# A change to a kernel

A Trainium2 kernel in raw Bass. Each change is traced through the code before it is run; then its result is given, and at the end why.

## The inputs

From the reference program:

~~~python
D_MODEL = 1024
BATCH = 1
SEQ = 128
DEPTH = 1
DEC_BATCH = 1
DEC_SEQ = 1024
PAST_LEN = 256
GRID_W = 64
GLA_HEADS = 4
GLA_DV = (D_MODEL // 2) // GLA_HEADS
GLA_DK = GLA_DV // 2
GLA_GATE_RANK = 16
GLA_GATE_NORM = 16.0
GLA_CHUNK = 64
HEAD_DIM = 64
ATT_HEADS = (D_MODEL // 2) // HEAD_DIM
KV_HEADS = ATT_HEADS // 4
Q_BLOCK = 128
ROPE_THETA = 10000.0
ROPE_AXIS_PAIRS = HEAD_DIM // 4
N_EXPERTS = 32
TOP_K = 4
EXPERT_FF = D_MODEL
SWIGLU_LIMIT = 7.0
SWIGLU_ALPHA = 1.702
RMS_EPS = 1e-6
SPLIT_SIZES = (GLA_HEADS * GLA_DK, GLA_HEADS * GLA_DK, GLA_HEADS * GLA_DV, GLA_HEADS * GLA_DV,
               GLA_GATE_RANK, GLA_GATE_RANK,
               ATT_HEADS * HEAD_DIM, KV_HEADS * HEAD_DIM, KV_HEADS * HEAD_DIM)
D_IN = sum(SPLIT_SIZES)
D_MIX = GLA_HEADS * GLA_DV + ATT_HEADS * HEAD_DIM
kernel_name = "hybrid_gla_gqa_moe_diffusion_step"
~~~

The reference program's inputs, by name, type and shape:

~~~text
x_prompt: float32 [1, 128, 1024]
x_sample: float32 [1, 1024, 1024]
c: float32 [1, 1024]
cache_k: float32 [1, 1, 256, 2, 64]
cache_v: float32 [1, 1, 256, 2, 64]
state_gla_fwd: float32 [1, 1, 4, 64, 128]
state_gla_bwd: float32 [1, 1, 4, 64, 128]
c_ctx: float32 [1024]
w_ada: float32 [1, 1024, 6144]
b_ada: float32 [1, 6144]
norm_mix: float32 [1, 1024]
w_in: float32 [1, 1024, 2336]
w_gate_f: float32 [1, 16, 256]
b_gate_f: float32 [1, 256]
w_gate_b: float32 [1, 16, 256]
b_gate_b: float32 [1, 256]
gla_norm: float32 [1, 128]
q_norm: float32 [1, 64]
k_norm: float32 [1, 64]
w_out: float32 [1, 1024, 1024]
norm_ffn: float32 [1, 1024]
w_router: float32 [1, 1024, 32]
b_router: float32 [1, 32]
w_gu: float32 [1, 32, 1024, 2048]
b_gu: float32 [1, 32, 2048]
w_down: float32 [1, 32, 1024, 1024]
b_down: float32 [1, 32, 1024]
final_norm: float32 [1024]
~~~

## The kernel

This version passes the check below. Parts that the changes do not touch are left out, as marked.

~~~python
import concourse.bass as bass
from concourse import mybir
from contextlib import ExitStack, contextmanager
P = 128
class Chain:
    def __init__(self, eng, sem):
        self.eng, self.sem, self.base, self.n = eng, sem, 0, 0
    def start(self, base=0):
        self.base, self.n = base, 0
    def link(self, ins):
        ins.then_inc(self.sem, 1)
        self.n += 1
        self.eng.wait_ge(self.sem, self.base + self.n)
def trunk_kernel(nc, t_in, t_out):
    F32, I32, U32 = mybir.dt.float32, mybir.dt.int32, mybir.dt.uint32
    ALU, ACT, AX = mybir.AluOpType, mybir.ActivationFunctionType, mybir.AxisListType
    ds = bass.ds
    DM = t_in["x_sample"].shape[2]
    KT = DM // P
    NS = t_in["x_sample"].shape[1] // P
    NT = NS + 1
    TOK = NT * P
    DIN = t_in["w_in"].shape[2]
    HD = t_in["q_norm"].shape[1]
    NH, GH, DV = 8, 4, P
    NKV = t_in["cache_k"].shape[3]
    NC = t_in["cache_k"].shape[2] // P
# ... lines 28 to 30 left out
    FF = t_in["w_down"].shape[2]
    EPS = 1e-6
    H = 512
    KEYS = (NS + NC) * P
# ... lines 35 to 43 left out
    BF = mybir.dt.bfloat16
# ... lines 45 to 58 left out
    def spread(row, n=P):
        return row.rearrange("(o n) -> o n", o=1).broadcast_to([n, row.shape[0]])
    ctx = ExitStack()
    with ctx:
        W = 53200
        AR = ctx.enter_context(nc.sbuf_tensor("arena", [P, W], F32))
        PS = ctx.enter_context(nc.psum_tensor("psum", [P, 8 * H], F32))
        sems = {}
        def sem(name):
            if name not in sems:
                sems[name] = nc.alloc_semaphore(name=name)
            return sems[name]
# ... lines 71 to 83 left out
        def ar(at, n, rows=P, r0=0):
            assert at + n <= W
            return AR[r0:r0 + rows, at:at + n]
        def r3(ap, a):
            return ap.rearrange("p (a b) -> p a b", a=a)
        qkT = r3(ar(0, 4 * TOK), 4)
        v_all = r3(ar(4608, NT * H), NT)
        ga_all = r3(ar(9216, NT * H), NT)
        qaT = r3(ar(13824, 4 * TOK), 4)
        kaT = ar(18432, TOK + NC * P)
        va = r3(ar(19840, (NT + NC) * P), NT + NC)
# ... lines 95 to 114 left out
        def sm(n, rows=P):
# ... lines 116 to 118 left out
        to = [52736]
        def kept(n, rows=P):
            to[0] += n
            return ar(to[0] - n, n, rows)
        ident = kept(P)
# ... lines 124 to 134 left out
        D = ar(22400, 4 * TOK).rearrange("p (d q t) -> p d q t", d=2, q=2)
        RING_B = [r3(ar(27008 + 4096 * i, 4096), KT) for i in range(3)]
        ab = [ar(41088 + TOK * i, TOK) for i in range(2)]
        lg = [ar(43392 + TOK * i, TOK) for i in range(2)]
        pre = ar(45696, TOK)
        keep = ar(46848, TOK)
# ... lines 141 to 147 left out
        S = r3(ar(36224, H), 4)
        St = r3(ar(36736, H), 4)
        seen = ar(37248, H).bitcast(I32)
        Sb = ar(27008, NT * 2 * H).rearrange("p (g u h c) -> p g u h c", g=NT, u=4, h=2)
        eq = ar(41088, H)
        ekc = ar(41600, H)
        qf = ar(42112, H)
        kfc = ar(42624, H)
# ... lines 156 to 170 stand in the diff
        h2T = ar(46592, DM)
        junkE = ar(47616, H).bitcast(mybir.dt.bfloat16)
        w_rt = r3(ar(48128, KT * NE), KT)
        zeros = ar(49984, DM)
        h2s = ar(6144, DM).bitcast(BF)
        spares = r3(ar(51072, TOPK * NE), TOPK)
        raw = [ar(at, 2048) for at in [13824 + 2048 * i for i in range(6)] + [5632 + 2048 * i for i in range(4)] + [50688]]
# ... lines 178 to 185 left out
        ys = [ar(DM * i, DM) for i in range(2)]
        xf = [ar(2 * DM + DM * i, DM) for i in range(2)]
        mG = [ar(4 * DM, DM), ar(5 * DM, DM)]
        fn = ar(6 * DM, DM)
        yf = [ar(7 * DM + DM * i, DM) for i in range(2)]
# ... lines 191 to 197 left out
        mx, nmx, rs, rrs = sm(8), sm(8), sm(8), sm(8)
# ... lines 199 to 211 left out
        def bank(b, n=H, off=0):
            return PS[:, b * H + off:b * H + off + n]
        def bc(ap, n):
            p_, a_ = ap.shape
            return ap.unsqueeze(2).broadcast_to([p_, a_, n])
        def wait(eng, sem_, value):
            eng.wait_ge(sem_, value)
            if not isinstance(value, int):
                eng.wait_ge(sem("ident_in"), 16)
        def settle(eng, steps):
            eng.sem_inc(sem(steps), 1)
        with stage("const_set norms_in pads_out modc_in modl_in w_in_in x_in0 x_in1 rope_in1") as block:
            @block.sync
            def _(sp):
                sp.dma_start(crow[0:KT, :], t_in["c"][0].rearrange("(j p) -> j p", p=P)).then_inc(sem("cond_in"), 16)
                sp.dma_start(crow[KT:2 * KT, :], t_in["c_ctx"].rearrange("(j p) -> j p", p=P)).then_inc(sem("cond_in"), 16)
                sp.dma_start(ident, t_in["ident"]).then_inc(sem("ident_in"), 16)
# ... lines 229 to 242 left out
            def _(act):
# ... lines 244 to 248 left out
                act.dma_start(nw[:, 0:HD], spread(t_in["q_norm"][0])).then_inc(sem("norms_in"), 16)
                act.dma_start(nw[:, HD:2 * HD], spread(t_in["k_norm"][0])).then_inc(sem("norms_in"), 16)
# ... lines 251 to 257 left out
                nc.scalar.activation(sgc, bank(7, 2 * KT), ACT.Sigmoid).then_inc(sem("cond_sig"), 1)
# ... lines 259 to 266 left out
            def _(pool):
# ... lines 268 to 274 left out
                nc.gpsimd.tensor_copy(identb, ident).then_inc(sem("const_set"), 1)
                pool.wait_ge(sem("braw_in"), 32)
                for i in range(3):
# ... lines 278 to 282 left out
                    if i < 2:
                        pool.wait_ge(sem("bias_part"), i + 1)
                        nc.gpsimd.tensor_tensor(braw, braw, bparts[i], ALU.subtract).then_inc(sem("bias_rest"), 1)
            @block.vector
            def _(dve):
                dve.wait_ge(sem("cond_sig"), 1)
                nc.vector.tensor_tensor(scT, bank(7, 2 * KT), sgc, ALU.mult).then_inc(sem("scT_ready"), 1)
                dve.wait_ge(sem("brow_in"), 32)
                own = Chain(dve, sem("own_a0"))
                for n in range(4):
                    piece = mrow[:, n * H:(n + 1) * H]
                    dve.wait_ge(sem("ada1_made"), n + 1)
                    add = nc.vector.tensor_tensor(piece, bank(n)[0:2, :], brow[:, n * H:(n + 1) * H], ALU.add)
                    if n < 2:
                        add.then_inc(sem("mod1_ready"), 1)
                    else:
                        own.link(add)
                        nc.vector.scalar_tensor_tensor(piece, piece, 1.0, nrow[:, (n - 2) * H:(n - 1) * H],
                                                       ALU.add, ALU.mult).then_inc(sem("mod1_ready"), 1)
            @block.tensor
            def _(pe):
                pe.wait_ge(sem("cond_in"), 32)
                pe.wait_ge(sem("ident_in"), 16)
                nc.tensor.transpose(bank(7, 2 * KT), crow, ident[0:2 * KT, 0:2 * KT]).then_inc(sem("condT_made"), 1)
# ... lines 307 to 494 left out
        with stage("pads_out state_in vecs_ready seen_in") as block:
# ... lines 496 to 546 left out
            def _(dve):
# ... lines 548 to 576 left out
                def ada(n):
                    to = mrow2[n % 2]
# ... lines 579 to 582 left out
                    add = nc.vector.tensor_tensor(to, bank(6 + n % 2)[0:2, :], brow2[n % 2], ALU.add)
                    if n in (4, 5):
                        own.link(add)
                        dve.wait_ge(sem("nrow2_in"), 32)
                        add = nc.vector.scalar_tensor_tensor(to, to, 1.0, nrow2[n % 2], ALU.add, ALU.mult)
# ... lines 588 to 617 left out
        with stage("pads_out seen_in") as block:
# ... lines 619 to 644 left out
            def _(pool):
# ... lines 646 to 649 left out
                with pool.Fori(0, NS) as i:
                    wait(pool, sem("stepped"), i)
                    for d, g in enumerate((i + 1, NS - i)):
                        for half in range(2):
                            rows = slice(64 * half, 64 * half + 64)
# ... lines 655 to 660 left out
            def _(dve):
                own = Chain(dve, sem("own_b2"))
                dve.wait_ge(sem("vecs_ready"), 1)
                def decay_keys(g):
                    wait(dve, sem("ek_made"), g + 1)
                    wait(dve, sem("kf_transposed"), g)
                    nc.vector.tensor_tensor(r4(kf), kT_tile(g), r4(ek), ALU.mult).then_inc(sem("kf_made"), 1)
                def keep_sums(g):
                    wait(dve, sem("sums_made"), g + 1)
                    for half in range(2):
                        rows = slice(64 * half, 64 * half + 64)
# ... lines 672 to 696 left out
            def _(pe):
                def turn(g):
                    wait(pe, sem("kf_made"), g + 1)
                    wait(pe, sem("kTM_made"), g)
                    for u in range(4):
                        last = nc.tensor.transpose(bank(0, P, u * P), kf[:, u * P:(u + 1) * P], ident)
                    last.then_inc(sem("kf_transposed"), 1)
                def add(g):
# ... lines 705 to 717 left out
        with stage("pads_out") as block:
            @block.scalar
            def _(act):
                def grow(g):
                    wait(act, sem("qk_decayed"), g)
                    nc.scalar.activation(r4(eq), D_tile(g), ACT.Exp, scale=1.0 / 16).then_inc(sem("eq_made"), 1)
                    nc.scalar.activation(r4(ekc), D_tile(g), ACT.Exp, scale=-1.0 / 16).then_inc(sem("ekc_made"), 1)
# ... lines 725 to 743 left out
            def _(dve):
                own = Chain(dve, sem("own_c"))
                dve.wait_ge(sem("sc_cleared"), 2)
                dve.wait_ge(sem("seen_in"), 16)
                def decay(g):
# ... lines 749 to 753 left out
                    nc.vector.tensor_tensor(r4(kfc), kT_tile(g), r4(ekc), ALU.mult).then_inc(sem("qk_decayed"), 1)
# ... lines 755 to 759 left out
                def gated(g):
                    own.start(g)
                    wait(dve, sem("o_squared"), g + 1)
                    nc.vector.tensor_reduce(so4, r3(osq, GH), AX.X, ALU.add).then_inc(sem("osq_read"), 1)
                    wait(dve, sem("osq_read"), g + 1)
                    nc.vector.tensor_scalar(vo4, so4, 1.0 / DV, EPS, ALU.mult, ALU.add).then_inc(sem("o_mean"), 1)
# ... lines 766 to 770 left out
                    nc.vector.tensor_tensor(gg, on, gg, ALU.mult).then_inc(sem("gla_done"), 1)
# ... lines 772 to 779 left out
            def _(pe):
                def score(g):
                    wait(pe, sem("qk_decayed"), g + 1)
                    wait(pe, sem("gla_masked"), g * 2)
                    for half in range(2):
                        rows = slice(64 * half, 64 * half + 64)
                        for u in range(4):
                            last = nc.tensor.matmul(bank(half, P, u * P), kfc[rows, u * P:(u + 1) * P], qf[rows, u * P:(u + 1) * P],
                                                    start=True, stop=True)
                    last.then_inc(sem("gla_scored"), 1)
                def mix(g):
                    wait(pe, sem("gla_done"), g)
                    wait(pe, sem("gla_masked"), g * 2 + 2)
                    for q in range(2):
                        out = bank(2 + q, 2 * P)
                        for d in range(2):
                            u = 2 * d + q
                            nc.tensor.matmul(out, qf[:, u * P:(u + 1) * P],
                                             Sb[:, ds(g, 1), u, :, :].rearrange("p o h c -> p (o h c)"), start=(d == 0), stop=False)
                        for half in range(2):
                            h = 2 * q + half
                            for d in range(2):
                                u = 2 * d + q
                                last = nc.tensor.matmul(bank(2 + q, P, half * P), sc[half][:, u * P:(u + 1) * P],
                                                        v_all[:, ds(g, 1), h * DV:(h + 1) * DV].rearrange("p o c -> p (o c)"),
                                                        start=False, stop=(half == 1 and d == 1))
                    last.then_inc(sem("gla_made"), 1)
                score(0)
                with pe.Fori(0, NT - 1) as g:
                    mix(g)
                    score(g + 1)
# ... lines 811 to 818 stand in the diff
                for a in range(NC):
                    sp.dma_start(kc[:, a, :], t_in["cache_k"][0, 0, a * P:(a + 1) * P].rearrange("s h d -> s (h d)")).then_inc(sem("cache_in"), 16)
                    sp.dma_start(va[:, NT + a, :], t_in["cache_v"][0, 0, a * P:(a + 1) * P].rearrange("s h d -> s (h d)")).then_inc(sem("cache_in"), 16)
# ... lines 822 to 955 stand in the diff
            j0 = c % 4 * 2
            if c < 8:
                lo = c // 4 * FF
                return w_gu_v[ds(e, 1), :, j0:j0 + 2, lo:lo + FF].rearrange("o p j n -> (o p) j n")
            return w_dn_v[ds(e, 1), :, j0:j0 + 2, :].rearrange("o p j n -> (o p) j n")
        def slot_of(c):
            return c if c < RAW_SLOTS else 7
        def raw_chunk(c):
            return r3(raw[slot_of(c)], 2)
        with stage(" ".join(f"w_in{c}" for c in range(EARLY))) as block:
            @block.sync
            def _(sp):
# ... lines 968 to 976 left out
                with sp.Fori(1, NT) as g:
# ... lines 978 to 982 left out
            def _(act):
                for c in range(EARLY):
                    act.dma_start(raw_chunk(c), chunk_src(0, c)).then_inc(sem(f"w_in{c}"), 16)
                act.wait_ge(sem("zeroed"), 1)
                for a in range(NT + 1):
                    act.dma_start(moe_d[a * P:(a + 1) * P, :], zeros).then_inc(sem("zeros_out"), 16)
                act.dma_start(h2_d[2 * TOK:2 * (TOK + PADS), :].rearrange("(p h) c -> p (h c)", h=2),
                              zeros.bitcast(BF)).then_inc(sem("zeros_out"), 16)
# ... lines 991 to 997 stand in the diff
                def h2_hi(g):
                    wait(act, sem("h2_made"), g + 1)
                    wait(act, sem("h2_out"), g * 16)
                    nc.scalar.activation(h2s.rearrange("p (h q c) -> p h q c", h=2, q=2)[:, :, 0, :],
                                         h2.rearrange("p (h c) -> p h c", h=2), ACT.Copy).then_inc(sem("h2_hi_made"), 1)
                def turned_h2(b):
                    wait(act, sem("h2_transposed"), b + 1)
                    wait(act, sem("routed"), b)
                    nc.scalar.activation(h2T, PS[:, 4 * H:6 * H], ACT.Copy).then_inc(sem("h2T_made"), 1)
                def gates_exp(b):
                    wait(act, sem("top_made"), b + 1)
                    nc.scalar.activation(exg, top8[:, 0:TOPK], ACT.Exp, bias=ntop, accum_out=gsum).then_inc(sem("gates_exp"), 1)
# ... lines 1010 to 1013 left out
                nc.scalar.activation(h2s.rearrange("p (h q c) -> p h q c", h=2, q=2)[:, :, 0, :],
                                     h2.rearrange("p (h c) -> p h c", h=2), ACT.Copy).then_inc(sem("h2_hi_made"), 1)
                with act.Fori(1, NT) as g:
# ... lines 1017 to 1020 left out
                    h2_hi(g)
                turned_h2(NT - 1)
                gates_exp(NT - 1)
            @block.gpsimd
            def _(pool):
                nc.gpsimd.memset(zeros, 0.0).then_inc(sem("zeroed"), 1)
# ... lines 1027 to 1034 stand in the diff
                def scatter(b):
                    wait(pool, sem("entries_made"), b + 1)
                    settle(pool, "pool_steps")
                    for k in range(TOPK):
                        pool.indirect_dma_start(out=list_d, out_offset=bass.IndirectOffsetOnAxis(ap=sloti[:, k:k + 1].bitcast(U32), axis=0),
                                                in_=ent[:, 4 * k:4 * k + 4], in_offset=None).then_inc(sem("listed_out"), 16)
# ... lines 1041 to 1043 left out
                with pool.Fori(1, NT - 1) as g:
# ... lines 1045 to 1048 left out
                pool.sem_inc(sem("mix_staged"), 1)
# ... lines 1050 to 1054 left out
            def _(dve):
                own = Chain(dve, sem("own_e"))
                FRONT_LINKS, BACK_LINKS = 1, 12
                def front(g, latent):
                    gate = mE[0 if latent else 1][0]
                    wait(dve, sem("projected"), g + 1)
                    wait(dve, sem("x1_out"), g * 16)
                    nc.vector.tensor_tensor(x1, PS[:, 0:DM], gate, ALU.mult).then_inc(sem("mix_gated"), 1)
                    wait(dve, sem("mix_gated"), g + 1)
                    wait(dve, sem("xr_in"), g * 16 + 16)
                    nc.vector.tensor_tensor(x1, x1, xr, ALU.add).then_inc(sem("x1_made"), 1)
                def norm(g, latent):
                    _, scale, shift = mE[0 if latent else 1]
                    wait(dve, sem("x1_squared"), g + 1)
                    nc.vector.tensor_scalar(msq, ss, 1.0 / DM, EPS, ALU.mult, ALU.add).then_inc(sem("x1_mean"), 1)
# ... lines 1070 to 1073 left out
                    nc.vector.tensor_tensor(h2, h2, shift, ALU.add).then_inc(sem("h2_made"), 1)
                    wait(dve, sem("h2_hi_made"), g + 1)
                    parts_of = h2s.rearrange("p (h q c) -> p h q c", h=2, q=2)
                    nc.vector.tensor_tensor(parts_of[:, :, 1, :], h2.rearrange("p (h c) -> p h c", h=2), parts_of[:, :, 0, :],
                                            ALU.subtract).then_inc(sem("h2_split"), 1)
                def pick(b):
# ... lines 1080 to 1085 left out
                    nc.vector.tensor_scalar(ntop, top8[:, 0:1], -1.0, None, ALU.mult).then_inc(sem("top_made"), 1)
                    own.link(nc.vector.tensor_copy(idxf, top8i))
                    own.link(nc.vector.tensor_scalar(picked, expert, idxf[:, 0:1], None, ALU.is_equal))
                    for k in range(1, TOPK):
                        ins = nc.vector.scalar_tensor_tensor(picked, expert, idxf[:, k:k + 1], picked, ALU.is_equal, ALU.add)
                        if k < TOPK - 1:
                            own.link(ins)
                    ins.then_inc(sem("picked_made"), 1)
                def enter(b):
# ... lines 1095 to 1104 left out
                    for k in range(TOPK):
                        ins = nc.vector.scalar_tensor_tensor(spares[:, k], expert, idxf[:, k:k + 1], place, ALU.is_equal, ALU.mult,
                                                             accum_out=slotf[:, k:k + 1])
# ... lines 1108 to 1112 left out
                with dve.Fori(1, NT) as g:
# ... lines 1114 to 1123 left out
                own.link(nc.vector.tensor_scalar(cnti, bank(6, NE), float(UNIT - 1), None, ALU.add))
                own.link(nc.vector.tensor_scalar(cnti, cnti, 6, None, ALU.arith_shift_right))
                own.link(nc.vector.tensor_scalar(ntl, cnti, 1.0, None, ALU.max))
                own.link(nc.vector.memset(tstart[:, 0:1], 0))
                own.link(nc.vector.tensor_tensor_scan(tstartf, ones[:, 0:NE], ntl, 0.0, ALU.mult, ALU.add))
                nc.vector.tensor_copy(tstart[:, 1:NE + 1], tstartf).then_inc(sem("tiles_known"), 1)
                nc.vector.tensor_scalar(tlast, tstartf, -1.0, None, ALU.add).then_inc(sem("tiles_known"), 1)
# ... lines 1131 to 1147 stand in the diff
                                                start=(j == 0), stop=(j == KT - 1))
                    if a == 1:
                        last.then_inc(sem("projected"), 1)
                def turn_h2(b):
                    wait(pe, sem("h2_made"), b + 1)
                    wait(pe, sem("h2T_made"), b)
                    for j in range(KT):
                        last = nc.tensor.transpose(PS[:, 4 * H + j * P:4 * H + (j + 1) * P], h2[:, j * P:(j + 1) * P], ident)
                    last.then_inc(sem("h2_transposed"), 1)
                def route(b):
                    wait(pe, sem("h2T_made"), b + 1)
                    wait(pe, sem("top_made"), b)
                    for j in range(KT):
                        last = nc.tensor.matmul(bank(6, NE), h2T[:, j * P:(j + 1) * P], w_rt[:, j, :], start=(j == 0), stop=(j == KT - 1))
# ... lines 1162 to 1218 left out
        B_GATE, B_UP, B_Y, B_ACT, B_X = range(5)
        with stage("") as block:
# ... lines 1221 to 1237 left out
            def _(pool):
# ... lines 1239 to 1242 left out
                nc.gpsimd.tensor_copy(slots, padid.broadcast_to([P, DELAY + 1])).then_inc(sem("held_made"), 1)
                pool.sem_inc(sem("x_turned"), 1)
# ... lines 1245 to 1250 left out
                def shift(j, fresh):
# ... lines 1252 to 1258 left out
                    else:
                        pool.sem_inc(sem("taken"), 1)
                    nc.gpsimd.tensor_copy(held[:, 2:2 * DELAY + 2], moved).then_inc(sem("taken"), 1)
                def add_up(j):
# ... lines 1263 to 1265 left out
                    pool.indirect_dma_start(out=moe_halves,
                                            out_offset=bass.IndirectOffsetOnAxis(ap=held.bitcast(U32)[:, 2 * DELAY:2 * DELAY + 1], axis=0),
                                            in_=yo, in_offset=None, compute_op=ALU.add).then_inc(sem("added_up"), 16)
# ... lines 1269 to 1293 left out
            def _(act):
                def bias_in(e, lo, hi_, name):
                    act.dma_start(brows[0:3, lo:hi_], bias_d[ds(e, 1), :, lo:hi_].rearrange("o r n -> (o r) n")).then_inc(sem(name), 16)
# ... lines 1297 to 1378 left out
            def _(dve):
# ... lines 1380 to 1382 left out
                def lo(e, c):
# ... lines 1384 to 1427 left out
            def _(pe):
                def turn_x(j):
                    wait(pe, sem("gathered"), j * 16 + 16)
                    to = bank(B_X).bitcast(BF)
# ... lines 1432 to 1439 left out
                def bias(b, lo):
# ... lines 1441 to 1485 left out
        with stage("") as block:
# ... lines 1487 to 1503 left out
            def _(act):
                def body(g, slot, n):
# ... lines 1506 to 1508 left out
                    to = t_out["y_prompt"][0] if n is None else t_out["y_sample"][0, ds(g * P - P, P), :]
# ... lines 1510 to 1539 left out
def constants(NS, NT, NE, LISTW, HD, grid_w=64, theta=10000.0):
    import numpy as np
    out = {"ident": np.eye(P, dtype=np.float32)}
    col, row = np.arange(P)[None, :], np.arange(P)[:, None]
# ... lines 1544 to 1566 left out
def kernel(**inputs):
# ... lines 1568 to 1573 left out
    t_in, t_out, given = {}, {}, {}
    for n, a in arrays.items():
        given[f"in_{n}"] = a
        t_in[n] = nc.dram_tensor(f"in_{n}", a.shape, mybir.dt.from_np(a.dtype), kind="ExternalInput").ap()
    for n, shape in _OUTS:
        t_out[n] = nc.dram_tensor(f"out_{n}", shape, mybir.dt.float32, kind="ExternalOutput").ap()
# ... lines 1580 to 1582 left out
~~~

## The check

Each version is built for the chip and then run in the instruction-level simulator with its race detector on. The run must end, and the outputs must be finite and agree with the reference within bounds. A version can fail by a data race, a semaphore race, a deadlock, NaN or inf, wrong values, a read of memory that it has not written, or a refusal by the build. The simulator fills memory that was never written with NaN and refuses most reads of bytes that still belong to an earlier tile.

## Change 1, to the kernel above

~~~diff
--- before.py
+++ after.py
@@ -156,15 +156,17 @@
         sc = [ar(43136 + H * i, H) for i in range(2)]
         osq = ar(44160, H)
         on = ar(44672, H)
-        oatt = r3(ar(36224, NT * H), NT)
+        oattT = r3(ar(36224, 4 * TOK), 4)
         qst = ar(45184, H)
-        pr = [ar(45696 + KEYS * i, KEYS) for i in range(2)]
-        pT = [ar(48256 + KEYS * i, KEYS) for i in range(2)]
+        pr = [ar(45696 + 2 * KEYS * i, 2 * KEYS) for i in range(2)]
+        pT = [ar(at, 2 * KEYS) for at in (22400, 6144)]
+        share = ar(24960, H)
+        mx3, mx2, c_sum, c_share = ar(25472, 3), ar(25475, 2), ar(25477, NH), ar(25485, NH)
         kc = r3(ar(50816, NC * P), NC)
         w_out = r3(ar(27008, KT * DM), KT)
         mE = [[ar(3 * DM * c + DM * i, DM) for i in range(3)] for c in range(2)]
         xr = ar(41472, DM)
-        mixs = ar(42496, DM)
+        mixs = ar(42496, H)
         x1 = ar(43520, DM)
         h2 = ar(44544, DM)
         mixT = ar(45568, DM)
@@ -811,8 +813,23 @@
                 mix(NT - 1)
         SCALE = float(HD) ** -0.5
         RG = NH // NKV
-        AHEAD = 2
-        head = lambda hh: (hh // RG, hh % RG)
+        PAIRS = NS * RG
+        BLOCKS = NS + NC
+        T_BANKS, O_BANK = (5, 6), 7
+        heads_rows = lambda v: slice(HD * v, HD * v + HD)
+        def cycles(eng, cycle):
+            for r in range(1, RG):
+                cycle(0, r)
+            with eng.Fori(1, NS) as t:
+                for r in range(RG):
+                    cycle(t, r)
+            cycle(NS, 0)
+            cycle(NS, 1)
+        scores_on = lambda t: not isinstance(t, int) or t < NS
+        mixes_on = lambda t, r: not isinstance(t, int) or t * RG + r >= 2
+        turns_on = lambda t, r: not isinstance(t, int) or t * RG + r <= PAIRS
+        closes = lambda t, r, at: r == at and not (isinstance(t, int) and t == 0)
+        t_bank = lambda m, i: T_BANKS[(m + i) % 2]
         with stage("pads_out mE_in w_out_in") as block:
             @block.sync
             def _(sp):
@@ -822,134 +839,207 @@
                 for c in range(2):
                     for i, r in enumerate((2, 4, 3)):
                         sp.dma_start(mE[c][i], spread(mod_d[c, r])).then_inc(sem("mE_in"), 16)
-                for j in range(KT):
+                for j in range(KT // 2):
                     sp.dma_start(w_out[:, j, :], w_out_v[:, j, :]).then_inc(sem("w_out_in"), 16)
+                for v in range(NKV):
+                    rows = t_in["w_out"][0, H + v * RG * HD:H + (v + 1) * RG * HD, :].rearrange("(r d) n -> d r n", d=HD)
+                    sp.dma_start(w_out[heads_rows(v), KT // 2:KT, :], rows).then_inc(sem("w_out_in"), 16)
             @block.gpsimd
             def _(pool):
                 def q_slices(g, n):
                     for r in range(RG):
                         if n is not None:
-                            wait(pool, sem("scored"), n + RG + r + 1)
+                            wait(pool, sem("scored"), n * 3 + r * 3 + 3)
                         nc.gpsimd.tensor_copy(qst[:, r * P:(r + 1) * P], qaT[:, r, ds(g * P, P)]).then_inc(sem("q_staged"), 1)
                 q_slices(1, None)
                 with pool.Fori(2, NT) as g:
-                    q_slices(g, g * NH - 2 * NH)
-                for r in range(AHEAD):
-                    pool.wait_ge(sem("scored"), (NS - 1) * NH + RG + r + 1)
-                    pool.sem_inc(sem("q_staged"), 1)
+                    q_slices(g, g * RG - 2 * RG)
             @block.scalar
             def _(act):
+                def exps(n, r):
+                    for v in range(NKV):
+                        at = v * RG + r
+                        wait(act, sem("max_made"), n * 2 + v + 1)
+                        nc.scalar.activation(pr[r % 2][:, v * KEYS:(v + 1) * KEYS], PS[:, v * KEYS:(v + 1) * KEYS], ACT.Exp,
+                                             bias=nmx[:, at:at + 1], scale=SCALE, accum_out=rs[:, at:at + 1]).then_inc(sem("exp_made"), 1)
                 act.wait_ge(sem("kcT_made"), 1)
-                nc.scalar.activation(kaT[:, TOK:TOK + NC * P], bank(7, NC * P), ACT.Copy).then_inc(sem("kcT_kept"), 1)
+                nc.scalar.activation(kaT[:, TOK:TOK + NC * P], bank(O_BANK, NC * P), ACT.Copy).then_inc(sem("kcT_kept"), 1)
                 act.wait_ge(sem("c_shifted"), 1)
-                nc.scalar.activation(pr[0][:, 0:NH * P], pr[0][:, 0:NH * P], ACT.Exp, scale=SCALE).then_inc(sem("c_exp"), 1)
+                nc.scalar.activation(pr[1][:, 0:NH * P], pr[1][:, 0:NH * P], ACT.Exp, scale=SCALE).then_inc(sem("c_exp"), 1)
                 act.wait_ge(sem("c_transposed"), 1)
-                nc.scalar.activation(pT[0][:, 0:NH * P], PS[:, 2 * H:4 * H], ACT.Copy).then_inc(sem("c_pT"), 1)
-                act.wait_ge(sem("max_made"), 1)
-                nc.scalar.activation(pr[0], PS[:, 0:KEYS], ACT.Exp, bias=nmx[:, 0:1], scale=SCALE,
-                                     accum_out=rs[:, 0:1]).then_inc(sem("exp_made"), 1)
-                with act.Fori(0, NS) as t:
-                    for hh in range(NH):
-                        n = t * NH + hh
-                        nx = (hh + 1) % NH
-                        wait(act, sem("p_transposed"), n * 3 + 1)
-                        nc.scalar.activation(pT[hh % 2][:, 0:H], bank(6), ACT.Copy).then_inc(sem("pT_first"), 1)
-                        wait(act, sem("max_made"), n + 2)
-                        nc.scalar.activation(pr[nx % 2], PS[:, (nx % 2) * 3 * H:(nx % 2) * 3 * H + KEYS], ACT.Exp,
-                                             bias=nmx[:, nx:nx + 1], scale=SCALE, accum_out=rs[:, nx:nx + 1]).then_inc(sem("exp_made"), 1)
+                nc.scalar.activation(pT[1][:, 0:NH * P], PS[:, T_BANKS[0] * H:(T_BANKS[0] + 2) * H], ACT.Copy).then_inc(sem("c_pT"), 1)
+                exps(0, 0)
+                act.wait_ge(sem("shares_spread"), 1)
+                nc.scalar.activation(share, bank(T_BANKS[0]), ACT.Copy).then_inc(sem("share_kept"), 1)
+                def cycle(t, r):
+                    n = t * RG + r
+                    m, p = n - 1, (r - 1) % 2
+                    if turns_on(t, r):
+                        for i in range(2):
+                            wait(act, sem("p_turned"), m * 5 + i + 1)
+                            nc.scalar.activation(pT[p][:, i * KEYS:i * KEYS + H], bank(t_bank(r - 1, i)), ACT.Copy).then_inc(sem("pT_act"), 1)
+                    if scores_on(t):
+                        exps(n, r)
+                    if closes(t, r, 0):
+                        wait(act, sem("shares_spread"), t + 1)
+                        wait(act, sem("norm_done"), t)
+                        nc.scalar.activation(share, bank(T_BANKS[0]), ACT.Copy).then_inc(sem("share_kept"), 1)
+                cycles(act, cycle)
             @block.vector
             def _(dve):
                 own = Chain(dve, sem("own_d"))
+                c_scores = r3(PS[:, T_BANKS[0] * H:(T_BANKS[0] + 2) * H], NH)
+                c_weights = r3(pr[1][:, 0:NH * P], NH)
                 dve.wait_ge(sem("c_scored"), 1)
-                own.link(nc.vector.tensor_reduce(mx, r3(PS[:, 0:NH * P], NH), AX.X, ALU.max))
-                nc.vector.tensor_tensor(r3(pr[0][:, 0:NH * P], NH), r3(PS[:, 0:NH * P], NH), bc(mx, P), ALU.subtract).then_inc(sem("c_shifted"), 1)
+                own.link(nc.vector.tensor_reduce(mx, c_scores, AX.X, ALU.max))
+                nc.vector.tensor_tensor(c_weights, c_scores, bc(mx, P), ALU.subtract).then_inc(sem("c_shifted"), 1)
+                own_l = Chain(dve, sem("own_dl"))
+                def peaks(n, r):
+                    own_l.start(n * 3)
+                    for a in range(3):
+                        wait(dve, sem("scored"), n * 3 + a + 1)
+                        nc.vector.tensor_reduce(mx3[:, a:a + 1], PS[:, a * H:min((a + 1) * H, KEYS)], AX.X, ALU.max)
+                    nc.vector.tensor_reduce(mx2[:, 0:1], PS[:, KEYS:3 * H], AX.X, ALU.max).then_inc(sem("shared_bank_read"), 1)
+                    wait(dve, sem("shared_bank_read"), n + 1)
+                    own_l.link(nc.vector.tensor_reduce(mx[:, r:r + 1], mx3, AX.X, ALU.max))
+                    nc.vector.tensor_scalar(nmx[:, r:r + 1], mx[:, r:r + 1], -SCALE, None, ALU.mult).then_inc(sem("max_made"), 1)
+                    own_l.link(nc.vector.tensor_reduce(mx2[:, 1:2], PS[:, 3 * H:2 * KEYS], AX.X, ALU.max))
+                    own_l.link(nc.vector.tensor_reduce(mx[:, RG + r:RG + r + 1], mx2, AX.X, ALU.max))
+                    nc.vector.tensor_scalar(nmx[:, RG + r:RG + r + 1], mx[:, RG + r:RG + r + 1], -SCALE, None, ALU.mult).then_inc(sem("max_made"), 1)
+                def close(g, mixed):
+                    wait(dve, sem("mixed"), mixed)
+                    wait(dve, sem("share_kept"), g + 1)
+                    nc.vector.tensor_tensor(oattT[:, :, ds(g * P, P)], r3(bank(O_BANK), RG), r3(share, RG), ALU.mult).then_inc(sem("norm_done"), 1)
                 dve.wait_ge(sem("c_exp"), 1)
-                own.link(nc.vector.tensor_reduce(rs, r3(pr[0][:, 0:NH * P], NH), AX.X, ALU.add))
-                own.link(nc.vector.reciprocal(rrs, rs))
+                own.link(nc.vector.tensor_reduce(c_sum, c_weights, AX.X, ALU.add))
+                nc.vector.reciprocal(c_share, c_sum).then_inc(sem("c_shares"), 1)
+                peaks(0, 0)
                 dve.wait_ge(sem("c_mixed"), 1)
-                nc.vector.tensor_tensor(r3(oatt[:, 0, :], NH), r3(bank(4), NH), bc(rrs, HD), ALU.mult).then_inc(sem("c_done"), 1)
-                own_l = Chain(dve, sem("own_dl"))
-                def top(n, hh):
-                    wait(dve, sem("scored"), n + 1)
-                    own_l.link(nc.vector.tensor_reduce(mx[:, hh:hh + 1], PS[:, (hh % 2) * 3 * H:(hh % 2) * 3 * H + KEYS], AX.X, ALU.max))
-                    nc.vector.tensor_scalar(nmx[:, hh:hh + 1], mx[:, hh:hh + 1], -SCALE, None, ALU.mult).then_inc(sem("max_made"), 1)
-                top(0, 0)
-                with dve.Fori(0, NS) as t:
-                    own_l.start(t * 2 * NH + 1)
-                    def finish(n, hh):
-                        wait(dve, sem("mixed"), n + 1)
-                        own_l.link(nc.vector.reciprocal(rrs[:, hh:hh + 1], rs[:, hh:hh + 1]))
-                        nc.vector.tensor_scalar(oatt[:, ds(t + 1, 1), hh * HD:(hh + 1) * HD], bank(7, HD, hh % RG * P + head(hh)[0] * HD).unsqueeze(1),
-                                                rrs[:, hh:hh + 1], None, ALU.mult).then_inc(sem("head_done"), 1)
-                    for hh in range(NH):
-                        n = t * NH + hh
-                        top(n + 1, (hh + 1) % NH)
-                        if hh >= 1:
-                            finish(n - 1, hh - 1)
-                        wait(dve, sem("p_transposed"), n * 3 + 2)
-                        nc.vector.tensor_copy(pT[hh % 2][:, H:2 * H], bank(6)).then_inc(sem("pT_rest"), 1)
-                        wait(dve, sem("p_transposed"), n * 3 + 3)
-                        nc.vector.tensor_copy(pT[hh % 2][:, 2 * H:KEYS], bank(6, 2 * P)).then_inc(sem("pT_rest"), 1)
-                    finish(n, NH - 1)
+                dve.wait_ge(sem("share_kept"), 1)
+                nc.vector.tensor_tensor(oattT[:, :, 0:P], r3(bank(O_BANK), RG), r3(share, RG), ALU.mult).then_inc(sem("norm_done"), 1)
+                def cycle(t, r):
+                    n = t * RG + r
+                    m, p = n - 1, (r - 1) % 2
+                    if turns_on(t, r):
+                        q = (r - 1) % RG
+                        wait(dve, sem("exp_made"), n * 2)
+                        if closes(t, r, 1):
+                            wait(dve, sem("shares_spread"), t + 1)
+                        nc.vector.reciprocal(rrs[:, q:q + RG + 1:RG], rs[:, q:q + RG + 1:RG]).then_inc(sem("rrs_made"), 1)
+                    if scores_on(t):
+                        peaks(n, r)
+                    if turns_on(t, r):
+                        for i in range(2, 5):
+                            wait(dve, sem("p_turned"), m * 5 + i + 1)
+                            if i < 4:
+                                to = pT[p][:, (i - 2) * KEYS + H:(i - 2) * KEYS + 2 * H]
+                                nc.vector.tensor_copy(to, bank(t_bank(r - 1, i))).then_inc(sem("pT_dve"), 1)
+                            else:
+                                to = pT[p].rearrange("p (v k) -> p v k", v=NKV)[:, :, 2 * H:KEYS]
+                                nc.vector.tensor_copy(to, r3(bank(t_bank(r - 1, i)), NKV)).then_inc(sem("pT_dve"), 1)
+                    if closes(t, r, 1):
+                        close(t, n - 1)
+                cycles(dve, cycle)
             @block.tensor
             def _(pe):
                 pe.wait_ge(sem("cache_in"), 16 * 2 * NC)
                 for a in range(NC):
-                    last = nc.tensor.transpose(bank(7, P, a * P), kc[:, a, :], ident)
+                    last = nc.tensor.transpose(bank(O_BANK, P, a * P), kc[:, a, :], ident)
                 last.then_inc(sem("kcT_made"), 1)
                 for hh in range(NH):
-                    v, r = head(hh)
-                    rows = slice(HD * v, HD * v + HD)
-                    last = nc.tensor.matmul(PS[:, hh * P:(hh + 1) * P], qaT[rows, r, 0:P], kaT[rows, 0:P], start=True, stop=True)
+                    v, r = hh // RG, hh % RG
+                    last = nc.tensor.matmul(PS[:, T_BANKS[0] * H + hh * P:T_BANKS[0] * H + (hh + 1) * P], qaT[heads_rows(v), r, 0:P],
+                                            kaT[heads_rows(v), 0:P], start=True, stop=True)
                 last.then_inc(sem("c_scored"), 1)
+                def score(n, r):
+                    wait(pe, sem("q_staged"), n + 1)
+                    for v, lo, hi_ in ((0, 0, H), (1, 0, H // 2), (1, H // 2, H // 2 + H), (0, H, 2 * H), (1, H // 2 + H, KEYS), (0, 2 * H, KEYS)):
+                        if (v, lo) == (0, 2 * H):
+                            wait(pe, sem("shared_bank_scored"), n + 1)
+                        ins = nc.tensor.matmul(PS[:, v * KEYS + lo:v * KEYS + hi_], qst[heads_rows(v), r * P:(r + 1) * P],
+                                               kaT[heads_rows(v), P + lo:P + hi_], start=True, stop=True)
+                        if v == 0:
+                            ins.then_inc(sem("scored"), 1)
+                        elif lo == 0:
+                            ins.then_inc(sem("shared_bank_scored"), 1)
+                def spread_shares(shares):
+                    for r in range(RG):
+                        for v in range(NKV):
+                            at = v * RG + r
+                            last = nc.tensor.matmul(bank(T_BANKS[0])[heads_rows(v), r * P:(r + 1) * P],
+                                                    shares[:, at:at + 1].broadcast_to([P, HD]), ident, start=True, stop=True)
+                    last.then_inc(sem("shares_spread"), 1)
+                pe.wait_ge(sem("kcT_kept"), 1)
+                score(0, 0)
                 pe.wait_ge(sem("c_exp"), 1)
                 for hh in range(NH):
-                    last = nc.tensor.transpose(PS[:, 2 * H + hh * P:2 * H + (hh + 1) * P], pr[0][:, hh * P:(hh + 1) * P], ident)
+                    last = nc.tensor.transpose(PS[:, T_BANKS[0] * H + hh * P:T_BANKS[0] * H + (hh + 1) * P], pr[1][:, hh * P:(hh + 1) * P], ident)
                 last.then_inc(sem("c_transposed"), 1)
                 pe.wait_ge(sem("c_pT"), 1)
-                for hh in range(NH):
-                    v, r = head(hh)
-                    last = nc.tensor.matmul(bank(4, HD, hh * HD), pT[0][:, hh * P:(hh + 1) * P], va[:, 0, v * HD:(v + 1) * HD], start=True, stop=True)
+                for v in range(NKV):
+                    last = nc.tensor.matmul(bank(O_BANK)[heads_rows(v)], va[:, 0, v * HD:(v + 1) * HD], pT[1][:, v * H:(v + 1) * H], start=True, stop=True)
                 last.then_inc(sem("c_mixed"), 1)
-                pe.wait_ge(sem("c_done"), 1)
-                pe.wait_ge(sem("kcT_kept"), 1)
-                def score(a, hh, tile):
-                    v, r = head(hh)
-                    rows = slice(HD * v, HD * v + HD)
-                    if a == 0 and v == 0:
-                        wait(pe, sem("q_staged"), tile * RG + (r + 1))
-                    w = min(H, KEYS - a * H)
-                    last = nc.tensor.matmul(bank((hh % 2) * 3 + a, w), qst[rows, r * P:(r + 1) * P],
-                                            kaT[rows, P + a * H:P + a * H + w], start=True, stop=True)
-                    if a == 2:
-                        last.then_inc(sem("scored"), 1)
-                for hh in range(AHEAD):
-                    for a in range(3):
-                        score(a, hh, 0)
-                with pe.Fori(0, NS) as t:
-                    for hh in range(NH):
-                        n = t * NH + hh
-                        v = head(hh)[0]
-                        later = ((hh + AHEAD) % NH, t + (hh + AHEAD) // NH)
-                        def turn(k0, k1):
-                            for k in range(k0, k1):
-                                last = nc.tensor.transpose(bank(6, P, (k - k0) * P), pr[hh % 2][:, k * P:(k + 1) * P], ident)
-                            last.then_inc(sem("p_transposed"), 1)
-                        wait(pe, sem("exp_made"), n + 1)
-                        wait(pe, sem("pT_rest"), n * 2)
-                        turn(0, 4)
-                        score(0, *later)
-                        wait(pe, sem("pT_first"), n + 1)
-                        turn(4, 8)
-                        score(1, *later)
-                        wait(pe, sem("pT_rest"), n * 2 + 1)
-                        turn(8, NS + NC)
-                        score(2, *later)
-                        for k in range(NS + NC):
-                            if k == 8:
-                                wait(pe, sem("pT_rest"), n * 2 + 2)
-                            last = nc.tensor.matmul(bank(7, P, hh % RG * P), pT[hh % 2][:, k * P:(k + 1) * P], va[:, 1 + k, :], start=(k == 0), stop=(k == NS + NC - 1))
-                        last.then_inc(sem("mixed"), 1)
+                pe.wait_ge(sem("c_shares"), 1)
+                spread_shares(c_share)
+                def cycle(t, r):
+                    n = t * RG + r
+                    m, q = n - 1, (r - 2) % RG
+                    def turn(i):
+                        if not turns_on(t, r):
+                            return
+                        blocks = ([(i % 2, i // 2 * 4 + k) for k in range(4)] if i < 4 else [(v, 8 + k) for v in range(NKV) for k in range(BLOCKS - 8)])
+                        for at, (v, k) in enumerate(blocks):
+                            last = nc.tensor.transpose(bank(t_bank(r - 1, i), P, at * P),
+                                                       pr[(r - 1) % 2][:, v * KEYS + k * P:v * KEYS + (k + 1) * P], ident)
+                        last.then_inc(sem("p_turned"), 1)
+                    def mix(k0, k1):
+                        if not mixes_on(t, r):
+                            return
+                        for k in range(k0, k1):
+                            for v in range(NKV):
+                                last = nc.tensor.matmul(bank(O_BANK)[heads_rows(v), q * P:(q + 1) * P], va[:, 1 + k, v * HD:(v + 1) * HD],
+                                                        pT[r % 2][:, v * KEYS + k * P:v * KEYS + (k + 1) * P], start=(k == 0), stop=(k == BLOCKS - 1))
+                        if k1 == BLOCKS:
+                            last.then_inc(sem("mixed"), 1)
+                    early = isinstance(t, int) and t == 0 and r == 1
+                    if turns_on(t, r):
+                        wait(pe, sem("exp_made"), n * 2 - 1)
+                        if not early:
+                            wait(pe, sem("pT_dve"), m * 3 - 1)
+                        if r == 1:
+                            wait(pe, sem("share_kept"), t + 1)
+                        turn(0)
+                    if scores_on(t):
+                        wait(pe, sem("exp_made"), n * 2)
+                        score(n, r)
+                    if turns_on(t, r):
+                        wait(pe, sem("exp_made"), n * 2)
+                        if not early:
+                            wait(pe, sem("pT_dve"), m * 3)
+                        turn(1)
+                    if mixes_on(t, r):
+                        wait(pe, sem("pT_act"), m * 2)
+                        wait(pe, sem("pT_dve"), m * 3)
+                        if r == 2:
+                            wait(pe, sem("norm_done"), t + 1)
+                    mix(0, 3)
+                    if turns_on(t, r):
+                        wait(pe, sem("pT_act"), m * 2 + 1)
+                        turn(2)
+                    mix(3, 6)
+                    if turns_on(t, r):
+                        wait(pe, sem("pT_act"), m * 2 + 2)
+                        turn(3)
+                    mix(6, 8)
+                    if turns_on(t, r):
+                        wait(pe, sem("pT_dve"), m * 3 + 1)
+                        turn(4)
+                    if closes(t, r, 0):
+                        wait(pe, sem("rrs_made"), n)
+                        wait(pe, sem("pT_dve"), m * 3 + 2)
+                        spread_shares(rrs)
+                    mix(8, BLOCKS)
+                cycles(pe, cycle)
         w_gu_v = t_in["w_gu"][0].rearrange("e (j p) n -> e p j n", p=P)
         w_dn_v = t_in["w_down"][0].rearrange("e (j p) n -> e p j n", p=P)
         def chunk_src(e, c):
@@ -991,7 +1081,7 @@
                 def turned_mix(g):
                     wait(act, sem("mix_transposed"), g + 1)
                     wait(act, sem("projected"), g)
-                    nc.scalar.activation(mixT, PS[:, 2 * H:4 * H], ACT.Copy).then_inc(sem("mixT_made"), 1)
+                    nc.scalar.activation(mixT[:, 0:H], bank(2), ACT.Copy).then_inc(sem("mixT_made"), 1)
                 def square(g):
                     wait(act, sem("x1_made"), g + 1)
                     nc.scalar.activation(junkE, x1, ACT.Square, accum_out=ss).then_inc(sem("x1_squared"), 1)
@@ -1027,8 +1117,9 @@
                 pool.wait_ge(sem("pads_out"), 16)
                 def stage_mix(g):
                     wait(pool, sem("mix_transposed"), g)
-                    nc.gpsimd.tensor_copy(mixs[:, 0:H], ga_all[:, ds(g, 1), :].rearrange("p o c -> p (o c)"))
-                    nc.gpsimd.tensor_copy(mixs[:, H:2 * H], oatt[:, ds(g, 1), :].rearrange("p o c -> p (o c)")).then_inc(sem("mix_staged"), 1)
+                    nc.gpsimd.tensor_copy(mixs, ga_all[:, ds(g, 1), :].rearrange("p o c -> p (o c)")).then_inc(sem("mix_staged"), 1)
+                    wait(pool, sem("projected"), g)
+                    nc.gpsimd.tensor_copy(r3(mixT[:, H:2 * H], 4), oattT[:, :, ds(g * P, P)]).then_inc(sem("attT_made"), 1)
                 def norm(g):
                     wait(pool, sem("x1_mean"), g + 1)
                     nc.gpsimd.tensor_tensor(rstd, msq, negh[:, 0:1], ALU.pow).then_inc(sem("x1_rstd"), 1)
@@ -1131,17 +1222,18 @@
             @block.tensor
             def _(pe):
                 pe.wait_ge(sem("mE_in"), 16 * 6)
-                pe.wait_ge(sem("w_out_in"), 16 * KT)
+                pe.wait_ge(sem("w_out_in"), 16 * (KT // 2 + NKV))
                 pe.wait_ge(sem("w_rt_in"), 16)
                 def turn_mix(g):
                     wait(pe, sem("mix_staged"), g + 1)
                     wait(pe, sem("mixT_made"), g)
-                    for j in range(KT):
-                        last = nc.tensor.transpose(PS[:, 2 * H + j * P:2 * H + (j + 1) * P], mixs[:, j * P:(j + 1) * P], ident)
+                    for j in range(KT // 2):
+                        last = nc.tensor.transpose(bank(2, P, j * P), mixs[:, j * P:(j + 1) * P], ident)
                     last.then_inc(sem("mix_transposed"), 1)
                 def project(g, a):
                     if a == 0:
                         wait(pe, sem("mixT_made"), g + 1)
+                        wait(pe, sem("attT_made"), g + 1)
                         wait(pe, sem("mix_gated"), g)
                     for j in range(KT):
                         last = nc.tensor.matmul(bank(a), mixT[:, j * P:(j + 1) * P], w_out[:, j, a * H:(a + 1) * H],
~~~

### Trace

1. The hunks in order.
   - Arena: `oatt` becomes `oattT` (36224). `pr` has 2560 words per slot, and `pT` sits at 22400 and 6144. `share`, `mx3`, `mx2`, `c_sum` and `c_share` are at 24960..25493. `mixs` shrinks to 512.
   - Attention helpers: `cycles`, the predicates, `T_BANKS` 5 and 6, `O_BANK` 7.
   - Attention stage: new `w_out` loads, Pool staging, and ACT, DVE and PE bodies with semaphores `p_turned`, `pT_act`, `pT_dve`, `rrs_made`, `shares_spread`, `share_kept`, `norm_done`, `shared_bank_scored`, `shared_bank_read`.
   - Next stage: `turned_mix` and `turn_mix` handle half of the mix each, and `stage_mix` and `project` get `attT_made`.

2. Sizes: NS=8, NT=9, TOK=1152, NC=2, KEYS=1280, RG=4, NKV=2, PAIRS=32, BLOCKS=10.
   - `oattT` is 36224..40832, as long as `oatt`. `pr` ends at 50816, where `kc` begins.
   - `pT[0]` 22400..24960 and the small buffers up to 25493 lie in `D` (22400..27008), last read by `grow` one stage earlier.
   - `pT[1]` 6144..8704 lies in `v_all`, last read by `mix` of that earlier stage. `mE` loads end at 6144 and `w_out` at 35200. No overlap appears.

3. Are score matmuls legal in PSUM? Head v owns columns 1280v..1280v+1280.
   - Head 0 pieces: bank 0, bank 1, half of bank 2. Head 1 pieces: 1280..1536 (bank 2), 1536..2048 (bank 3), 2048..2560 (bank 4). None crosses a bank.
   - Bank 2 is written from two row tiles, and the Trainium skill's PSUM page says such writes may collide. The line `wait(pe, sem("shared_bank_scored"), n + 1)` holds the head 0 piece until the head 1 piece completes. The context scores put v=0 in bank 5 and v=1 in bank 6.

4. `peaks`, pair n: `scored` rises to 3n+1, 3n+2, 3n+3 for banks 0, 1, 2.
   - DVE reads bank a only after 3n+a+1. By 3n+3 all the head 1 pieces, issued earlier, are complete, since matmuls finish in program order.
   - After `shared_bank_read` n+1 come `mx` and `nmx`, and `max_made` 2n+1 lets ACT read banks 0 to 2 while DVE reads 1536..2560, banks 3 and 4. Bank 2 is therefore not shared at that moment. Head 1's exp waits for 2n+2, after the last reduce.
   - The `own_l` links are three per call, matching `start(n * 3)`.

5. Can `score(n)` overwrite unread scores? It waits `exp_made` 2n, both exps of pair n-1, which themselves follow every DVE reduce. Pair 0 starts free. On `qst`, Pool waits scored 3(n+r)+3, the final matmul of the pair that read that slice. For g=2, r=0 this is 3; PE wants `q_staged` 5 for pair 4, and Pool then delivers it. The total is 32, what pair 31 asks for.

6. Transpose banks. At cycle r, turn i uses `T_BANKS[(r-1+i)%2]`.
   - r=1: 5,6,5,6,5. r=2: 6,5,6,5,6. r=0: 6,5,6,5,6. r=3: 5,6,5,6,5.
   - Turn 0 reuses the bank of the previous turn 3: `pT_dve` 3m-1 is (m-1)*3+2, its copy. Turn 1 reuses turn 4's: 3m. Turns 2 and 3 wait `pT_act` 2m+1 and 2m+2, and turn 4 waits 3m+1. Each matches the reader of that bank.
   - The r=3 to r=0 step: r=3 ends 6,5 and r=0 starts 6,5, so the parity holds.

7. Question: does `spread_shares` in bank 5 collide? It runs at r=0 after turn 4 (bank 6). Bank 5 last held turn 3, read at `pT_dve` 3m+2, which is awaited. The next write of bank 5 is turn 0 at r=1, behind `share_kept` t+1. At (0,1) the value needed is 1, from the context share copy. That excludes an overlap.

8. `pr` and `pT` reuse.
   - Exps of pair n overwrite pair n-2's `pr`, turned in cycle n-1. `max_made` depends on score n, issued after those turns.
   - Cycle n writes `pT[(r-1)%2]`, last read by the mix of cycle n-1. The copies wait for `p_turned`, issued after that mix. PE's mix of pair n-2 waits `pT_act` 2m and `pT_dve` 3m, exactly pairs 0..n-2.

9. Shares. `rs` of pair m is read after `exp_made` 2n. The slice q:q+5:4 gives columns q and q+4; q=3 gives 3 and 7.
   - At (t,0), `rrs_made` 4t covers all four r of tile t-1. The next write of q=0, at (t,1), waits `shares_spread` t+1.
   - `rs` is rewritten four pairs later, behind `max_made` issued after the reciprocal.
   - The spread computes out[d, query] = shares[query] through `ident`, K=128, M=64, at partition 0 or 64. Column tiles of one bank on disjoint partitions are allowed.

10. Output accumulation. In bank 7, v=0 uses quadrants 0 and 1 and v=1 uses 2 and 3, so interleaved groups do not clear each other's bits. Successive q finish before the next starts.
    - `close(t, 4t)` at (t,1) needs mixed 4t, which that cycle's mix of pair 4t-1 gives. PE's mix at (t,2) waits `norm_done` t+1. At (0,2) this is 1, the context close.

11. Context prologue: could it lock?
    - PE: kcT, context scores, `kcT_kept`, score 0, `c_exp`, transposes, `c_pT`, `c_mixed`, `c_shares`, spread.
    - ACT: kcT copy, exp, pT copy, exps(0,0), share. DVE: shift, sums, `c_shares`, peaks(0,0), then close.
    - exps(0,0) needs peaks(0,0), which needs only score 0 and `c_exp`. The graph is acyclic.

12. Steady and last trips. At (t,0) ACT's share copy comes after its exps. PE's spread needs DVE copies that follow `peaks(n)`, and these follow `score(n)`, issued earlier. `norm_done` t is from (t-1,1). (8,0) has n=32: turns on, scores off, `rrs_made` 32. (8,1) has turns off, the mix waits `pT_act` 64 and `pT_dve` 96, all produced, and mixed reaches 32 for `close(8, 32)`.

13. Values. Head v*4+r, dim d lands at partition 64v+d, slot r. The `w_out` rows H+256v+64r+d are loaded to partition 64v+d, block 4+r. `mixT[:, H:2H]` takes slots in order r, so products pair correctly. Load count 4+2 matches `16 * (KT // 2 + NKV)`. `va[:, 1 + k]` lines up with `kaT` from column P.

14. Next stage. Pool writes `mixT[:, H:2H]` after `projected` g, ACT the lower half likewise, and `project` waits for both.
    - Could Pool's added wait lock? `mix_staged` is incremented before it, so `turn_mix(g)` is not blocked. `project(g-1)` needs stage_mix(g-1) and `front(g-2)`, hence earlier norms. The loop order in the omitted Pool and PE lines is not shown; the printed lines form no cycle.

15. Operands: `close` has one PSUM input, Pool touches SBUF only, and the stride-0 stationary column is read along the free dimension. The Trainium skill does not say that a zero step is barred there.

16. Nothing printed fails. The riskiest access is bank 2, shared by two row tiles and by ACT and DVE. It is closed by `wait(pe, sem("shared_bank_scored"), n + 1)` and `wait(dve, sem("shared_bank_read"), n + 1)`. The forecast is a pass; the remaining doubt is Pool's new `projected` wait among unseen lines.

Verdict before the run: it passes the check (chance of passing: 83 in 100).

### Result

The version passed the check. It also gave the right result on a Trainium2 chip.

## Why change 1 passed

A near version failed with a data race:

~~~text
PsumBankConflict: PSUM bank conflict (core 0): PE WRITE(psum) and the earlier PE WRITE(psum) both use PSUM bank 2, partitions 0-31, and nothing orders them: the earlier instruction is PE instruction #975 and engine PE is only synchronized with PE instructions through #965. PSUM collision: two Tensor Engine matmuls from different row tiles (stationary operands at SBUF partitions 64 and 0, tiling mode 64x128) write the same PSUM bank quadrant (partitions 0-127 and 0-127) without ordering. The PE array runs different row tiles of one tiling mode concurrently; on trn2 this is NRT error 1004 (PSUM_COLLISION) at 4 or more fp32 columns per matmul and silently wrong sums at 1-2 columns.
[cut]
~~~

From that version to this one (the hunks that bear on the fault; one other is left out):

~~~diff
--- before.py
+++ after.py
@@ -899,9 +899,11 @@
                     for a in range(3):
                         wait(dve, sem("scored"), n * 3 + a + 1)
-                        last = nc.vector.tensor_reduce(mx3[:, a:a + 1], PS[:, a * H:min((a + 1) * H, KEYS)], AX.X, ALU.max)
-                    own_l.link(last)
+                        nc.vector.tensor_reduce(mx3[:, a:a + 1], PS[:, a * H:min((a + 1) * H, KEYS)], AX.X, ALU.max)
+                    nc.vector.tensor_reduce(mx2[:, 0:1], PS[:, KEYS:3 * H], AX.X, ALU.max).then_inc(sem("shared_bank_read"), 1)
+                    wait(dve, sem("shared_bank_read"), n + 1)
                     own_l.link(nc.vector.tensor_reduce(mx[:, r:r + 1], mx3, AX.X, ALU.max))
                     nc.vector.tensor_scalar(nmx[:, r:r + 1], mx[:, r:r + 1], -SCALE, None, ALU.mult).then_inc(sem("max_made"), 1)
-                    own_l.link(nc.vector.tensor_reduce(mx[:, RG + r:RG + r + 1], PS[:, KEYS:2 * KEYS], AX.X, ALU.max))
+                    own_l.link(nc.vector.tensor_reduce(mx2[:, 1:2], PS[:, 3 * H:2 * KEYS], AX.X, ALU.max))
+                    own_l.link(nc.vector.tensor_reduce(mx[:, RG + r:RG + r + 1], mx2, AX.X, ALU.max))
                     nc.vector.tensor_scalar(nmx[:, RG + r:RG + r + 1], mx[:, RG + r:RG + r + 1], -SCALE, None, ALU.mult).then_inc(sem("max_made"), 1)
                 def close(g, mixed):
@@ -953,8 +955,12 @@
                     wait(pe, sem("q_staged"), n + 1)
                     for v, lo, hi_ in ((0, 0, H), (1, 0, H // 2), (1, H // 2, H // 2 + H), (0, H, 2 * H), (1, H // 2 + H, KEYS), (0, 2 * H, KEYS)):
+                        if (v, lo) == (0, 2 * H):
+                            wait(pe, sem("shared_bank_scored"), n + 1)
                         ins = nc.tensor.matmul(PS[:, v * KEYS + lo:v * KEYS + hi_], qst[heads_rows(v), r * P:(r + 1) * P],
                                                kaT[heads_rows(v), P + lo:P + hi_], start=True, stop=True)
                         if v == 0:
                             ins.then_inc(sem("scored"), 1)
+                        elif lo == 0:
+                            ins.then_inc(sem("shared_bank_scored"), 1)
                 def spread_shares(shares):
                     for r in range(RG):
~~~

The tightest place is PSUM bank 2. With KEYS = 1280, head 0's last score piece fills columns 1024..1280 and head 1's first piece fills 1280..1536, so both lie in that bank. Head 0's stationary operand starts at SBUF partition 0 and head 1's at 64, so they are different row tiles. The rule, stated by the message and by the Trainium skill's PSUM page, is that two row tiles of one tiling mode must not write one bank quadrant unordered.

The near version issued both pieces with no wait between them. Its message names PE writes on bank 2 with operands at partitions 64 and 0, which fits this pair. Here `ins.then_inc(sem("shared_bank_scored"), 1)` on head 1's piece and `wait(pe, sem("shared_bank_scored"), n + 1)` before head 0's piece order them.

The same edit splits the reading. The near version reduced `PS[:, KEYS:2 * KEYS]`, bank 2 included, after the first `max_made`, when ACT's head 0 exp could read bank 2. Now that part is reduced first and `wait(dve, sem("shared_bank_read"), n + 1)` precedes `max_made`. That collision is likely too, but its message does not show it.

The trace in hindsight. The forecast was right. Steps 3 and 4 decided it: they found the bank shared by two row tiles and by ACT and DVE, and closed both with the lines the near version lacks. Recounted, the waits in steps 5 to 8 and 12 hold: `scored` 3(n+r)+3, `pT_dve` 3m-1, 3m and 3m+2, 64 and 96 at the last mix, mixed 32.

Step 12 is false at t = 1 in "`norm_done` t is from (t-1,1)": `closes` is off at (0,1), so the value 1 comes from the context close, and the wait holds all the same. Step 2's "last read by `mix` of that earlier stage" agrees with the printed lines: `pT[1]`, 6144..8704, lies within `v_all`, 4608..9216, and no printed line of a later stage reads `v_all`. Lines are left out there, so the step could not be proved from the print; the pass settles it. Step 14 rested on left-out Pool and PE loop order; the pass settles that doubt as well.

To carry over. When score outputs of two heads are packed so that a PSUM bank quadrant is shared, check that matmuls from different row tiles of one tiling mode into it are ordered by a wait or an explicit drain, and that one engine finishes reading it before another starts.
